# A change to a kernel

A Trainium2 kernel in raw Bass. Each change is traced through the code before it is run; then its result is given, and at the end why.

## The inputs

From the reference program:

~~~python
D_MODEL = 2048
BATCH = 1
SEQ = 256
DEPTH = 1
HEAD_DIM = 128
D_MIX = D_MODEL
N_MIX_HEADS = D_MIX // HEAD_DIM
N_GMLP_GROUPS = N_MIX_HEADS // 4
N_RET_HEADS = (N_MIX_HEADS - N_GMLP_GROUPS) // 2
N_MLA_HEADS = N_MIX_HEADS - N_GMLP_GROUPS - N_RET_HEADS
RET_WIDTH = N_RET_HEADS * HEAD_DIM
MLA_WIDTH = N_MLA_HEADS * HEAD_DIM
GMLP_WIDTH = N_GMLP_GROUPS * HEAD_DIM
Q_LORA_RANK = D_MODEL // 4
KV_LORA_RANK = 512
QK_NOPE_DIM = 128
QK_ROPE_DIM = 64
V_HEAD_DIM = HEAD_DIM
QK_HEAD_DIM = QK_NOPE_DIM + QK_ROPE_DIM
CHUNK = 128
BLOCK_Q = 128
D_FF = ((8 * D_MODEL // 3 + 255) // 256) * 256
ROPE_BASE = 10000.0
EPS = 1e-6
IN_SIZES = [RET_WIDTH, RET_WIDTH, RET_WIDTH, RET_WIDTH,
            Q_LORA_RANK, KV_LORA_RANK, QK_ROPE_DIM,
            GMLP_WIDTH, GMLP_WIDTH]
IN_SPLITS = [int(s) for s in np.cumsum(IN_SIZES)[:-1]]
D_IN = int(sum(IN_SIZES))
kernel_name = "hybrid_retention_mla_gmlp_swiglu"
_drawn_inputs = setup_inputs
def setup_inputs(seed: int = 0) -> dict:
    key = jax.random.key(seed)
    ks = jax.random.split(key, 20)
    f32 = jnp.float32
    def w(k, shape, fan_in):
        return jax.random.normal(k, shape, f32) * (fan_in ** -0.5)
    def gain(k, shape):
        return 1.0 + 0.02 * jax.random.normal(k, shape, f32)
    L = DEPTH
    tri = jnp.tril(jnp.ones((CHUNK, CHUNK), f32))
    w_s = jax.random.normal(ks[10], (L, N_GMLP_GROUPS, CHUNK, CHUNK), f32) * (CHUNK ** -0.5) * tri
    return {
        "x": jax.random.normal(ks[0], (BATCH, SEQ, D_MODEL), f32),
        "positions": jnp.broadcast_to(jnp.arange(SEQ, dtype=jnp.int32), (BATCH, SEQ)),
        "attn_norm": gain(ks[1], (L, D_MODEL)),
        "w_in": w(ks[2], (L, D_MODEL, D_IN), D_MODEL),
        "mla_q_norm": gain(ks[3], (L, Q_LORA_RANK)),
        "w_uq": w(ks[4], (L, Q_LORA_RANK, N_MLA_HEADS * QK_HEAD_DIM), Q_LORA_RANK),
        "mla_kv_norm": gain(ks[5], (L, KV_LORA_RANK)),
        "w_ukv": w(ks[6], (L, KV_LORA_RANK, N_MLA_HEADS * (QK_NOPE_DIM + V_HEAD_DIM)), KV_LORA_RANK),
        "gmlp_v_norm": gain(ks[7], (L, GMLP_WIDTH)),
        "gmlp_w_s": w_s,
        "gmlp_b_s": 1.0 + 0.02 * jax.random.normal(ks[11], (L, N_GMLP_GROUPS, CHUNK), f32),
        "mix_norm": gain(ks[12], (L, D_MIX)),
        "w_out": w(ks[13], (L, D_MIX, D_MODEL), D_MIX),
        "ffn_norm": gain(ks[14], (L, D_MODEL)),
        "w_gate": w(ks[15], (L, D_MODEL, D_FF), D_MODEL),
        "w_up": w(ks[16], (L, D_MODEL, D_FF), D_MODEL),
        "w_down": w(ks[17], (L, D_FF, D_MODEL), D_FF),
        "final_norm": gain(ks[18], (D_MODEL,)),
    }
def setup_inputs(seed=0):
    import zlib
    import numpy as np
    out = dict(_drawn_inputs(seed))
    spreads = {}
    factors = {'mla_q_norm': 6.444,
     'mla_kv_norm': 4.258,
     'gmlp_v_norm': 8.0,
     'gmlp_b_s': 8.0,
     'mix_norm': 4.099,
     'ffn_norm': 4.75,
     'final_norm': 2.828}
    for name, (base, spread) in spreads.items():
        noise = np.random.default_rng([zlib.crc32(name.encode()), seed]).standard_normal(out[name].shape)
        drawn = base * np.exp(spread * noise) if base else spread * noise
        out[name] = __import__('jax').numpy.asarray(drawn.astype(out[name].dtype))
    for name, factor in factors.items():
        out[name] = (out[name] * factor).astype(out[name].dtype)
    return out
~~~

## The kernel

This version passes the check below. Parts that the changes do not touch are left out, as marked.

~~~python
from contextlib import ExitStack
import numpy as np
import concourse.bass as bass
from concourse import mybir
F32 = mybir.dt.float32
F32R = mybir.dt.float32r
I32 = mybir.dt.int32
ACT = mybir.ActivationFunctionType
ALU = mybir.AluOpType
AX = mybir.AxisListType
P = 128
TOK = 2
D = 2048
KT = D // P
COLS = 512
KC = 4
RING = 4
AHEAD = 3
# ... lines 19 to 21 left out
D_FF = 5632
FS = D_FF // COLS
HKT = D_FF // P
# ... lines 25 to 31 left out
FF0 = 66
FB = KT // 2
DN0 = FF0 + FS * FB
# ... lines 35 to 40 stand in the diff
OUT_ORDER = [(0, 0), (1, 0), (0, 1), (1, 1), (0, 2), (1, 2), (0, 3), (1, 3)] + [
    (s, g) for s in (2, 3) for g in range(4)]
READERS = {"rt": "a", "rs": "v", "ro": "a", "cq": "av", "ck": "av", "pt": "a",
# ... lines 44 to 74 left out
    return sum(engine in READERS[u[0]] for u in ORDER[:n + 1])
def build(nc, t):
    with ExitStack() as ctx:
        base = (nc.sbuf_base + 31) // 32 * 32
        def at(name, offset, shape, dt=F32):
            return nc.alloc_sbuf_tensor_at(name, [P, *shape], dt, offset=base + offset)
        def sem(name):
            return ctx.enter_context(nc.semaphore(name))
        K = 1024
        raw = [at(f"raw{i}", 8 * K * i, [KC, COLS]) for i in range(RING)]
        w_lo = [at(f"w_lo{i}", 8 * K * i, [KC, COLS], F32R) for i in range(RING)]
        w_hi = [at(f"w_hi{i}", 32 * K + 8 * K * i, [KC, COLS], F32R) for i in range(RING)]
        t_sum = [at(f"t_sum{i}", 64 * K + 8 * K * i, [4, COLS]) for i in range(2)]
        t_lo = [at(f"t_lo{i}", 64 * K + 8 * K * i, [4, COLS], F32R) for i in range(2)]
        t_hi = [at(f"t_hi{i}", 80 * K + 8 * K * i, [4, COLS], F32R) for i in range(2)]
        xin = at("xin", 96 * K, [TOK, D])
# ... lines 91 to 94 left out
        for p in range(FB):
            blocks = [7, P] if p in SUMS else [2, 2 * P]
            size = 4 * blocks[0] * blocks[1]
            xp_hi.append(at(f"xp_hi{p}", offset, blocks, F32R))
            xp_lo.append(at(f"xp_lo{p}", offset + size, blocks, F32R))
            offset += 2 * size
        H0 = 153 * K
        assert offset <= H0
        hid = at("hid", H0, [HKT, 2 * P])
# ... lines 104 to 111 stand in the diff
        cqT_hi, cqT_lo = at("cqT_hi", H0 + 12 * K, [4, 2 * P], F32R), at("cqT_lo", H0 + 28 * K, [4, 2 * P], F32R)
        Z0 = 64 * K
        z_ret = at("z_ret", Z0, [TOK, 3072])
# ... lines 115 to 147 left out
        cos_r = at("cos_r", SG, [TOK, P])
        sin_r = at("sin_r", SG + 1 * K, [TOK, P])
        cos_m = at("cos_m", SG + 2 * K, [TOK, PE_W])
# ... lines 151 to 158 stand in the diff
        gcols = at("gcols", SM + 1024, [G_ROWS])
        inv = at("inv", SM + 1280, [96])
        S = at("stats", SM + 1664, [192])
        pos_i = at("pos_i", SM + 2432, [TOK], I32)
        assert base + SM + 2464 <= nc.sbuf_usable_end
# ... lines 164 to 169 left out
        eps, pos_f = stat(1), stat(TOK)
        smax, nmax, psums, rinv = stat(2), stat(2), stat(2), stat(6)
        ss_x2, ss_x3 = stat(8), stat(8)
        class Norm:
            def __init__(self, name, n):
                self.ss, self.rms, self.r = stat(n), stat(n), stat(n)
                self.squared = sem(f"{name}_squared")
                self.summed = sem(f"{name}_summed")
                self.rooted = sem(f"{name}_rooted")
                self.ready = sem(f"{name}_rstd")
        nx, ncq, nck, nx2, nx3 = (Norm(n, TOK) for n in ("x", "cq", "ck", "x2", "x3"))
# ... lines 181 to 183 left out
        ps = ctx.enter_context(nc.psum_tensor("ps", [P, 8, 512], F32))
        bank = [ps[:, i, :] for i in range(8)]
# ... lines 186 to 188 left out
        raw_in = [sem(f"raw_in{i}") for i in range(4)]
        half_in = [sem("half_in0"), sem("half_in1")]
        half_hi, half_lo, warm_set = sem("half_hi"), sem("half_lo"), sem("warm_set")
        hi_ready, lo_ready = sem("hi_ready"), sem("lo_ready")
        chunk_used = sem("chunk_used")
        xT_in = [sem(f"xT_in{i}") for i in range(4)]
        x_in = [sem("x_in0"), sem("x_in1")]
        xT_hi_made, xT_made = sem("xT_hi_made"), sem("xT_made")
        gains_in, ident_in, consts_in, causal_in, pos_in = (
            sem(n) for n in ("gains_in", "ident_in", "consts_in", "causal_in", "pos_in"))
        ws_in, vgain_in, fnorm_in = sem("ws_in"), sem("vgain_in"), sem("fnorm_in")
        eps_set = sem("eps_set")
        unit_filled = sem("unit_filled")
        unit_act, unit_dve = sem("unit_act"), sem("unit_dve")
        acc_done, acc_free = sem("acc_done"), sem("acc_free")
        first_free = sem("first_free")
        xs_filled, xs_sum, xs_hi, xs_made = sem("xs_filled"), sem("xs_sum"), sem("xs_hi"), sem("xs_made")
        sum_step, tops_hi = sem("sum_step"), sem("tops_hi")
        mix_done, mix_first, mix_step = sem("mix_done"), sem("mix_first"), sem("mix_step")
# ... lines 208 to 215 stand in the diff
        pool_step, dve_step = sem("pool_step"), sem("dve_step")
        rotated, silu_g, ret_ready = sem("rotated"), sem("silu_g"), sem("ret_ready")
        cq_scaled, ck_scaled = sem("cq_scaled"), sem("ck_scaled")
        kpe_put, pe_rotated = sem("kpe_put"), sem("pe_rotated")
        masked, exped, inverted = sem("masked"), sem("exped"), sem("inverted")
        ws_masked, gv_ready, gm_sum = sem("ws_masked"), sem("gv_ready"), sem("gm_sum")
        mla_ready, gm_ready = sem("mla_ready"), sem("gm_ready")
        gained, scaled_act, scaled_dve = sem("gained"), sem("scaled_act"), sem("scaled_dve")
        table_set, out_done = sem("table_set"), sem("out_done")
        ACC_C, ACC_G, ACC_O = 10, 16, 20
        DONE_C, DONE_G, DONE_O = 6, 9, 11
        x_v = t["x"].rearrange("b (t p) c -> p (b t) c", p=P)
# ... lines 228 to 234 stand in the diff
                return C_W[(n - C0) // 4]
            return 384 if UQ0 <= n < UKV0 else COLS
        block = ctx.enter_context(nc.Block())
        @block.sync
        def _(sp):
            def load(n, slot, src):
                sp.wait_ge(chunk_used, n - (RING - 1))
                k, c = src.shape[1], src.shape[2]
                sp.dma_start(raw[slot][:, 0:k, 0:c], src).then_inc(raw_in[slot], 16)
            for n in range(4):
                sp.dma_start(xT_raw[:, 4 * n:4 * n + 4, :], xT_v[:, 4 * n:4 * n + 4, :]).then_inc(xT_in[n], 16)
                if n < 2:
                    sp.dma_start(raw[n][:, 0:2, :], w["w_in"][:, 4 * n:4 * n + 2, 0:COLS]).then_inc(half_in[n], 16)
                    sp.dma_start(raw[n][:, 2:4, :], w["w_in"][:, 4 * n + 2:4 * n + 4, 0:COLS]).then_inc(raw_in[n], 16)
                else:
                    sp.dma_start(raw[n][:], w["w_in"][:, 4 * n:4 * n + 4, 0:COLS]).then_inc(raw_in[n], 16)
            with sp.Fori(1, 6) as i:
                col = sp.snap(i * COLS)
# ... lines 253 to 260 left out
            for n in range(UKV0, G0):
                load(n, n % 4, w["w_ukv"][:, :, (n - UKV0) * 512:(n - UKV0 + 1) * 512])
            for n in range(G0, O0):
                s, p = divmod(n - G0, 4)
                c = (GV_BASE, GU_BASE)[s]
                load(n, n % 4, w["w_in"][:, 4 * p:4 * p + 4, c:c + COLS])
            for n in range(O0, FF0):
                s, g = OUT_ORDER[n - O0]
                load(n, n % 4, w["w_out"][:, 4 * g:4 * g + 4, s * COLS:(s + 1) * COLS])
            def load_rows(n, slot, src):
                sp.wait_ge(chunk_used, n - (RING - 1))
                sp.dma_start(raw[slot][:].rearrange("p a b -> p (a b)").unsqueeze(1), src).then_inc(raw_in[slot], 16)
            with sp.Fori(0, FS) as i:
                for p in range(FB):
# ... lines 275 to 281 stand in the diff
            sp.wait_ge(out_done, 16 * 2 * TOK)
        @block.gpsimd
        def _(pool):
# ... lines 285 to 295 left out
            parts, rest = [], 2.0 * np.pi
# ... lines 297 to 321 left out
        def _(act):
# ... lines 323 to 497 left out
            def prep_hi(i, q, parts="bt"):
                slot, p = (FF0 + q) % 4, q % FB
# ... lines 500 to 504 left out
                s, done = SUMS.index(p), SUMS.index(p) + NS * (q // FB)
# ... lines 506 to 512 left out
            for n in range(G0, FF0):
# ... lines 514 to 552 left out
                if n == G0 + 4:
                    act.wait_ge(acc_free, ACC_G + 2)
                    nc.scalar.activation(sq_g[:], z_gv[:], ACT.Square).then_inc(ngv.squared, 1)
                    root(ngv, 1, P)
                if n == G0 + 7:
                    act.wait_ge(unit_act, read_by("a", INDEX[("mo", MH - 1)]))
                    nc.scalar.activation(sq_mla, y_mla[:], ACT.Square).then_inc(nmla.squared, 1)
                if n == O0 + 1:
                    act.wait_ge(gm_sum, GH)
                    nc.scalar.activation(sq_g[:], z_gu[:], ACT.Square).then_inc(ngm.squared, 1)
                    root(ngm, 1, P)
                if n in x2_step:
                    s = x2_step[n]
                    for b in range(TOK):
                        act.wait_ge(acc_free, ACC_O + 2 * s + b + 1)
                        if s + b:
                            act.wait_ge(nx2.squared, 2 * s + b)
                        nc.scalar.activation(sq_g[:, 0, :], xin[:, b, s * COLS:(s + 1) * COLS], ACT.Square,
                                             accum_out=ss_x2[:, b * 4 + s:b * 4 + s + 1]).then_inc(nx2.squared, 1)
            def keep_hidden(i, banks):
                for u in range(2):
# ... lines 574 to 586 stand in the diff
                        for j, u in enumerate(UNITS[FF0]):
                            act.wait_ge(unit_filled, INDEX[u] + 1)
                            split_pair_hi(u, late_bank[j])
                        prep_hi(i, 2, "t")
                    elif p == 0:
                        keep_hidden(i, (3, 3))
                    if p == 4:
                        act.wait_ge(mix_done, i * 2 + 1)
                        if not first:
                            act.wait_ge(mixed, i * 2)
                        nc.scalar.activation(mix[:, 0, :], bank[4], ACT.Copy).then_inc(mix_first, 1)
                    if p == FB - 1:
                        if first:
                            act.wait_ge(nx2.ready, 1)
                        for b in range(TOK):
                            act.wait_ge(ffn_done, i * 3 + (2 * b + 1))
# ... lines 603 to 609 stand in the diff
                        root(nx2, 1, D)
            ffn(0, first=True)
# ... lines 612 to 640 stand in the diff
                act.dma_start(out_v[:, b, 0:ACT_OUT], cols).then_inc(out_done, 16)
        @block.vector
        def _(dve):
# ... lines 644 to 649 left out
            def low(n, k=KC, c=COLS):
                dve.wait_ge(hi_ready, n + 1)
                nc.vector.tensor_tensor(w_lo[n % 4][:, 0:k, 0:c], raw[n % 4][:, 0:k, 0:c],
                                        w_hi[n % 4][:, 0:k, 0:c].bitcast(F32), ALU.subtract).then_inc(lo_ready, 1)
            def low_at(i, body, n, k=KC):
                dve.wait_ge(hi_ready, i * body + (n + 1))
                nc.vector.tensor_tensor(w_lo[n % 4][:, 0:k, :], raw[n % 4][:, 0:k, :],
                                        w_hi[n % 4][:, 0:k, :].bitcast(F32), ALU.subtract).then_inc(lo_ready, 1)
# ... lines 658 to 806 left out
            def prep_lo(i, q, parts="sl"):
                n, slot, p = FF0 + q, (FF0 + q) % 4, q % FB
# ... lines 809 to 813 left out
                s, done = SUMS.index(p) % 2, SUMS.index(p) + NS * (q // FB)
                t1, t3, t2, t4 = (t_sum[s][:, j, :] for j in range(4))
                b12, b22, b21 = raw[slot][:, 0, :], raw[slot][:, 2, :], raw[slot][:, 3, :]
# ... lines 817 to 834 left out
            for n in range(G0, FF0):
                if n in out_step:
                    s = out_step[n]
                    dve.wait_ge(acc_done, DONE_O + s + 1)
                    for b in range(TOK):
                        if b:
                            dve.wait_ge(chunk_used, n + 1)
                        cols = xin[:, b, s * COLS:(s + 1) * COLS]
# ... lines 843 to 856 left out
                for u in UNITS.get(n, []):
# ... lines 858 to 871 left out
                    elif kind == "gs":
# ... lines 873 to 875 left out
                        for j in range(2):
                            g = 2 * h + j
                            cols = z_gu[:, :, g * P:(g + 1) * P]
# ... lines 879 to 896 left out
                if n == G0 + 6:
                    dve.wait_ge(vgain_in, 16)
                    nc.vector.tensor_tensor(z_gv[:], z_gv[:], vgain.unsqueeze(1).to_broadcast([P, TOK, COLS]),
                                            ALU.mult).then_inc(gv_ready, 1)
# ... lines 901 to 907 left out
            def mix_sums(i):
                u3_u4, v = mix[:, 1:3, :], mix[:, 3, :]
                dve.wait_ge(mix_first, i + 1)
                dve.wait_ge(mix_done, i * 2 + 2)
                nc.vector.tensor_tensor(v, mix[:, 0, :], bank[5], ALU.subtract).then_inc(mix_step, 1)
                dve.wait_ge(mix_step, i * 3 + 1)
                nc.vector.tensor_tensor(u3_u4, ps[:, 6:8, :], v.unsqueeze(1).to_broadcast([P, 2, COLS]),
# ... lines 915 to 937 stand in the diff
                        for j, u in enumerate(UNITS[FF0]):
                            dve.wait_ge(unit_filled, INDEX[u] + 1)
                            split_pair_lo(u, late_bank[j])
# ... lines 941 to 949 stand in the diff
                            if b == 0:
                                dve.wait_ge(ffn_done, i * 3 + 2)
                            else:
                                dve.wait_ge(chunk_used, i * FB + (FF0 + FB))
                            nc.vector.scalar_tensor_tensor(out=gate[:, b, :], in0=bank[2 + b],
# ... lines 955 to 961 stand in the diff
                        dve.wait_ge(nx2.squared, 8)
                        nc.vector.tensor_reduce(nx2.ss, ss_x2.rearrange("p (t s) -> p t s", t=TOK), AX.X,
                                                ALU.add).then_inc(nx2.summed, 1)
                        invert(nx2)
            ffn(0, first=True)
# ... lines 967 to 1003 stand in the diff
        def _(pe_):
            def product(out, hi, lo, w_h, w_l, start, stop):
                nc.tensor.matmul(out, hi, w_h, start=start, stop=False)
                nc.tensor.matmul(out, hi, w_l, start=False, stop=False)
                return nc.tensor.matmul(out, lo, w_h, start=False, stop=stop)
            def rows(n, b, src_hi, src_lo, kts, banks, start, stop, width=COLS, first=0):
                cols = slice(b * P, (b + 1) * P)
                for j, k in enumerate(kts):
                    mm = product(bank[banks + b][:, 0:width], src_hi[:, k, cols], src_lo[:, k, cols],
                                 w_hi[n % 4][:, first + j, 0:width], w_lo[n % 4][:, first + j, 0:width],
                                 start and j == 0, stop and j == len(kts) - 1)
                return mm
            def chunk(n, src_hi, src_lo, kts, banks, start, stop, width=COLS, free=None, i=0, body=0, done=None):
                pe_.wait_ge(lo_ready, i * body + (n + 1))
# ... lines 1018 to 1037 left out
            def turn_tiles(b, src, kt):
                for k in range(2):
                    for tb in range(TOK):
                        mm = turn(b[:, k * 256 + tb * P:k * 256 + (tb + 1) * P], src[:, tb, (kt + k) * P:(kt + k + 1) * P])
                return mm
# ... lines 1043 to 1152 left out
            for n in range(UQ0, G0):
# ... lines 1154 to 1166 left out
                for h in range(2):
                    cols = slice(h * head_w, h * head_w + P)
# ... lines 1169 to 1174 left out
                for b in range(TOK):
                    toks = slice(b * P, (b + 1) * P)
                    for k in range(4):
                        parts = [m[:, k, 0:2 * head_w].rearrange("p (h c) -> p h c", h=2)[:, :, off:off + rest] for m in (hi, lo)]
# ... lines 1179 to 1195 left out
            def group(out, x_hi, x_lo, w_h, w_l, start, stop, resumed=False):
                n = 3 * len(x_hi)
                for j in range(len(x_hi)):
                    for m, (x, wt) in enumerate(((x_hi[j], w_h[j]), (x_hi[j], w_l[j]), (x_lo[j], w_h[j]))):
                        mm = nc.tensor.matmul(out, x, wt, start=start and j + m == 0, stop=stop and 3 * j + m == n - 1,
                                              skip_group_check=resumed)
                return mm
            def hidden_turn(i, u):
                if u == 0:
                    pe_.wait_ge(hid_made, i * 2)
                else:
                    pe_.wait_ge(hid_kept, i * 2 - 1)
                turn_tiles(bank[3], gate, 2 * u).then_inc(turned, 1)
# ... lines 1209 to 1212 left out
            def sums_chunk(i, p, first, late=False):
                slot, s = (FF0 + p) % 4, SUMS.index(p)
                start, stop = s == 0, s == NS - 1
                bare = {"b11": 1, "b22": 2, "b21": 3}
                tops = {"t1": 0, "t3": 1, "t2": 2, "t4": 3}
# ... lines 1218 to 1227 left out
                for out, x, right in products[6:] if late else products[:6] if first and start else products:
# ... lines 1229 to 1239 left out
                    if right in bare:
                        j, hi, lo = bare[right], w_hi[slot], w_lo[slot]
                    else:
                        j, hi, lo = tops[right], t_hi[s % 2], t_lo[s % 2]
# ... lines 1244 to 1249 left out
            def plain_chunk(i, p, first):
                slot = (FF0 + p) % 4
                if first:
                    after(unit_dve, "v", ("xt2", p))
                sides = ((0, 0), (1, 0), (0, 1), (1, 1)) if p in (5, 6) else ((0, 0), (0, 1), (1, 0), (1, 1))
                for g, (b, up) in enumerate(sides):
# ... lines 1256 to 1262 left out
                    toks = slice(b * P, (b + 1) * P)
                    cols = (1, 3) if not up else (0, 2)
# ... lines 1265 to 1267 left out
                    if p == 5 and g == 1:
                        mm.then_inc(part_done, 1)
                    if p == FB - 1 and g < 3:
                        mm.then_inc(ffn_done, 1)
                mm.then_inc(chunk_used, 1)
            def ffn(i, first=False):
                for p in range(FB):
                    pe_.wait_ge(lo_ready, i * FB + (FF0 + p + 1))
# ... lines 1276 to 1278 left out
                        plain_chunk(i, p, first)
                    if p == 0 and not first:
                        hidden_turn(i, 0)
# ... lines 1282 to 1341 stand in the diff
    log_gamma = np.log1p(-np.exp2(-5.0 - np.arange(RH, dtype=np.float64)))
    rel = i[None, :] - i[:, None]
    near = np.where(rel >= 0, np.exp(log_gamma[:, None, None] * np.maximum(rel, 0.0)), 0.0)
    far = np.exp(log_gamma[:, None, None] * (rel + P))
    decay = np.concatenate([near, far], axis=2).transpose(1, 0, 2) * P ** -0.5
    return {
        "inv": np.broadcast_to(inv.astype(np.float32), (P, 96)).copy(),
        "ident": np.eye(P, dtype=np.float32),
        "decay": decay.astype(np.float32).copy(),
        "causal": np.where(i[None, :] <= i[:, None], 0.0, -1e30).astype(np.float32),
    }
# ... lines 1353 to 1359 stand in the diff
    from concourse.bass_utils import run_bass_kernel_spmd as _run
    nc = _bacc.Bacc("TRN2", target_bir_lowering=False, num_devices=1,
                    dynamic_dma_scratch_size=1024)
    arrays, t = {}, {}
    laid = {
# ... lines 1365 to 1370 stand in the diff
        a = np.ascontiguousarray(a)
        arrays[f"in_{name}"] = a
        t[name] = nc.dram_tensor(f"in_{name}", a.shape, mybir.dt.from_np(a.dtype), kind="ExternalInput").ap()
    t["out"] = nc.dram_tensor("out_0", (1, TOK * P, D), F32, kind="ExternalOutput").ap()
# ... lines 1375 to 1377 left out
~~~

## The check

Each version is built for the chip and then run in the instruction-level simulator with its race detector on. The run must end, and the outputs must be finite and agree with the reference within bounds. A version can fail by a data race, a semaphore race, a deadlock, NaN or inf, wrong values, a read of memory that it has not written, or a refusal by the build. The simulator fills memory that was never written with NaN and refuses most reads of bytes that still belong to an earlier tile.

## Change 1, to the kernel above

~~~diff
--- before.py
+++ after.py
@@ -35,6 +35,9 @@
 N_CHUNKS = DN0 + HKT
 SUMS = (0, 2, 4)
 NS = len(SUMS)
+DQ = HKT // 2
+DSUMS = (0, 4, 8, 12, 16)
+DNS = len(DSUMS)
 ACT_OUT = 768
 C_BASE, GU_BASE, GV_BASE = 3072, 4160, 4672
 C_W = [512, 288, 288]
@@ -104,8 +107,9 @@
         mix = at("mix", H0 + 44 * K, [4, COLS])
         gate = at("gate", H0 + 52 * K, [TOK, COLS])
         xf = at("xf", H0 + 56 * K, [8, P])
-        dx_hi = [at(f"dx_hi{i}", H0 + 56 * K + 2 * K * i, [2 * P], F32R) for i in range(RING)]
-        dx_lo = [at(f"dx_lo{i}", H0 + 57 * K + 2 * K * i, [2 * P], F32R) for i in range(RING)]
+        xo_hi = [at(f"xo_hi{i}", 112 * K + 8 * K * i, [8, P], F32R) for i in range(RING)]
+        xo_lo = [at(f"xo_lo{i}", 116 * K + 8 * K * i, [8, P], F32R) for i in range(RING)]
+        sf = at("sf", 144 * K, [4, P])
         yT_hi = at("yT_hi", H0, [KT, 2 * P], F32R)
         yT_lo = at("yT_lo", H0 + 16 * K, [KT, 2 * P], F32R)
         ckT_hi, ckT_lo = at("ckT_hi", H0 + 8 * K, [4, 2 * P], F32R), at("ckT_lo", H0 + 24 * K, [4, 2 * P], F32R)
@@ -151,8 +155,8 @@
         sin_m = at("sin_m", SG + 2 * K + 512, [TOK, PE_W])
         warm = at("warm", SG, [COLS], mybir.dt.bfloat16)
         sq_g = at("sq_g", SG, [TOK, COLS])
-        fnorm = at("fnorm", 112 * K, [D])
-        junk_f = at("junk_f", 120 * K, [TOK, 4, COLS])
+        fnorm = at("fnorm", H0 + 56 * K, [D])
+        junk_f = at("junk_f", H0 + 52 * K, [TOK, COLS])
         SM = H0 + 64 * K
         ident = at("ident", SM, [P])
         causal = at("causal", SM + 512, [P])
@@ -208,8 +212,8 @@
         part_done, mixed = sem("part_done"), sem("mixed")
         ffn_done, gate_set, hid_made = sem("ffn_done"), sem("gate_set"), sem("hid_made")
         turned, hid_kept = sem("turned"), sem("hid_kept")
-        dx_split, dx_made = sem("dx_split"), sem("dx_made")
-        res_done, res_added = sem("res_done"), sem("res_added")
+        xo_split, xo_step, xo_made = sem("xo_split"), sem("xo_step"), sem("xo_made")
+        res_step = sem("res_step")
         down_done = sem("down_done")
         proj_done, proj_free = sem("proj_done"), sem("proj_free")
         angles, sines, trig = sem("angles"), sem("sines"), sem("trig")
@@ -228,7 +232,8 @@
         xT_v = t["xT"].rearrange("(k p) n -> p k n", p=P)
         out_v = t["out"].rearrange("b (t p) c -> p (b t) c", p=P)
         w = {n: t[n].rearrange("l (k p) n -> p (l k) n", p=P)
-             for n in ("w_in", "w_uq", "w_ukv", "w_out", "w_down")}
+             for n in ("w_in", "w_uq", "w_ukv", "w_out")}
+        w_dn = t["w_dn"].rearrange("(a p) c -> p a c", p=P)
         w_gu = t["w_gu"].rearrange("(a p) c -> p a c", p=P)
         def width(n):
             if C0 <= n < UQ0:
@@ -275,7 +280,7 @@
                     load_rows(i * FB + (FF0 + p), (FF0 + p) % 4, w_gu[:, bass.ds(i * FB + p, 1), :])
             with sp.Fori(0, HKT // 4) as i:
                 for p in range(4):
-                    load_rows(i * 4 + (DN0 + p), (DN0 + p) % 4, w["w_down"][:, bass.ds(i * 4 + p, 1), :])
+                    load_rows(i * 4 + (DN0 + p), (DN0 + p) % 4, w_dn[:, bass.ds(i * 4 + p, 1), :])
             for b in range(TOK):
                 sp.wait_ge(scaled_dve, b + 1)
                 sp.dma_start(out_v[:, b, ACT_OUT:D], xin[:, b, ACT_OUT:D]).then_inc(out_done, 16)
@@ -574,13 +579,22 @@
                     act.wait_ge(turned, i * 2 + (u - 1))
                     nc.scalar.activation(hid[:, bass.ds(i * 4 + (2 * u - 4), 2), :].rearrange("p a b -> p (a b)"),
                                          bank[banks[u]], ACT.Copy).then_inc(hid_kept, 1)
-            def down_hi(i, k):
-                n = DN0 + k
-                act.wait_ge(raw_in[n % 4], i * 16 + 16 * (n // 4 + 1))
-                nc.scalar.activation(w_hi[n % 4][:], raw[n % 4][:], ACT.Copy).then_inc(hi_ready, 1)
-                act.wait_ge(hid_kept, 2 * FS if k >= HKT - 4 else 2 * FS - 2)
-                nc.scalar.activation(dx_hi[k % 4][:], hid[:, bass.ds(i * 4 + k, 1), :].rearrange("p a b -> p (a b)"),
-                                     ACT.Copy).then_inc(dx_split, 1)
+            def down_sums_before(m):
+                return sum(d % DQ in DSUMS for d in range(m))
+            def down_hi(m):
+                n, q, slot = DN0 + m, m % DQ, (DN0 + m) % 4
+                act.wait_ge(raw_in[slot], 16 * (n // 4 + 1))
+                blocks = slice(1, 4) if q in DSUMS else slice(0, 4)
+                nc.scalar.activation(w_hi[slot][:, blocks, :], raw[slot][:, blocks, :], ACT.Copy).then_inc(hi_ready, 1)
+                act.wait_ge(hid_kept, 2 * FS if q >= DQ - 2 else 2 * FS - 2)
+                nc.scalar.activation(xo_hi[m % 4][:, 0:4, :].rearrange("p a b -> p (a b)"),
+                                     hid[:, 2 * q:2 * q + 2, :].rearrange("p a b -> p (a b)"), ACT.Copy).then_inc(xo_split, 1)
+                if q in DSUMS:
+                    s = down_sums_before(m)
+                    act.wait_ge(sum_step, 3 * (NS * FS + s + 1))
+                    nc.scalar.activation(t_hi[s % 2][:], t_sum[s % 2][:], ACT.Copy).then_inc(tops_hi, 1)
+                    act.wait_ge(xo_step, 3 * (s + 1))
+                    nc.scalar.activation(xo_hi[m % 4][:, 4:8, :], sf[:], ACT.Copy).then_inc(xo_split, 1)
             def ffn(i, first=False, last=False):
                 for p in range(FB):
                     if p == 0 and first:
@@ -603,7 +617,7 @@
                             nc.scalar.activation(gate[:, b, :], bank[b], ACT.Silu,
                                                  scale=nx2.r[:, b:b + 1]).then_inc(gate_set, 1)
                     if last and p + AHEAD >= FB:
-                        down_hi(0, p + AHEAD - FB)
+                        down_hi(p + AHEAD - FB)
                     else:
                         prep_hi(i, p + AHEAD)
                     if first and p == 0:
@@ -612,29 +626,44 @@
             with act.Fori(1, FS - 1) as i:
                 ffn(i)
             ffn(FS - 1, last=True)
-            for k in range(4):
-                if k == 0:
-                    keep_hidden(FS, (2, 3))
+            nc.scalar.activation(nx3.rms[:, 0:1], eps, ACT.Sqrt).then_inc(table_set, 1)
+            def square_bank(h, b, up):
+                done = 4 * h + 2 * b + up
+                if done == 3:
+                    act.wait_ge(chunk_used, DN0 + DQ)
+                else:
+                    act.wait_ge(down_done, done + (1 if h == 0 else 0))
+                if done >= 2:
+                    act.wait_ge(nx3.squared, done - 1)
+                c = 4 * b + 2 * h + up
+                nc.scalar.activation(junk_f[:, done % 2, :], bank[2 * up + b], ACT.Square,
+                                     accum_out=ss_x3[:, c:c + 1]).then_inc(nx3.squared, 1)
+            for m in range(2 * DQ):
+                h, q = divmod(m, DQ)
+                if m == 0:
+                    keep_hidden(FS, (3, 3))
                     act.wait_ge(chunk_used, DN0)
                     act.dma_start(fnorm[:], t["final_norm"].partition_broadcast(P)).then_inc(fnorm_in, 16)
-                down_hi(0, k + AHEAD)
-            with act.Fori(1, HKT // 4 - 1) as i:
-                for k in range(4):
-                    down_hi(i, k + AHEAD)
-            down_hi(0, HKT - 1)
-            nc.scalar.activation(nx3.rms[:, 0:1], eps, ACT.Sqrt).then_inc(table_set, 1)
+                if q == DSUMS[-1]:
+                    act.wait_ge(mix_done, 2 * (FS + h) + 1)
+                    act.wait_ge(mixed, 2 * (FS + h))
+                    nc.scalar.activation(mix[:, 0, :], bank[4], ACT.Copy).then_inc(mix_first, 1)
+                if m == DQ - 1:
+                    for b in range(TOK):
+                        for up in range(2):
+                            square_bank(0, b, up)
+                if m + AHEAD < 2 * DQ:
+                    down_hi(m + AHEAD)
             for b in range(TOK):
-                for c in range(4):
-                    act.wait_ge(down_done, 4 * b + c + 1)
-                    nc.scalar.activation(junk_f[:, b, c, :], bank[4 - 4 * b + c], ACT.Square,
-                                         accum_out=ss_x3[:, 4 * b + c:4 * b + c + 1]).then_inc(nx3.squared, 1)
+                for up in range(2):
+                    square_bank(1, b, up)
                 act.wait_ge(nx3.summed, b + 1)
                 if b == 0:
                     act.wait_ge(table_set, 2)
                 nc.scalar.activation(nx3.rms[:, b:b + 1], nx3.ss[:, b:b + 1], ACT.Sqrt, bias=eps,
                                      scale=1.0 / D).then_inc(nx3.rooted, 1)
                 act.wait_ge(nx3.ready, b + 1)
-                act.wait_ge(gained, 4 * b + 4)
+                act.wait_ge(gained, 4 + 2 * b + 2)
                 cols = xin[:, b, 0:ACT_OUT]
                 nc.scalar.activation(cols, cols, ACT.Copy, scale=nx3.r[:, b:b + 1]).then_inc(scaled_act, 1)
                 act.wait_ge(scaled_act, b + 1)
@@ -915,23 +944,60 @@
                                         ALU.add).then_inc(mix_step, 1)
                 dve.wait_ge(mix_step, i * 3 + 2)
                 nc.vector.tensor_tensor(v, bank[7], mix[:, 1, :], ALU.add).then_inc(mix_step, 1)
-            def mix_banks(i, half):
+            def mix_banks(i, half, used):
                 if half == 0:
                     dve.wait_ge(part_done, i + 1)
                 else:
-                    dve.wait_ge(chunk_used, i * FB + (FF0 + 6))
+                    dve.wait_ge(chunk_used, used)
                     dve.wait_ge(mix_step, i * 3 + 3)
                 banks = ps[:, 2 * half:2 * half + 2, :]
                 nc.vector.tensor_tensor(banks, banks, mix[:, 2 * half:2 * half + 2, :],
                                         ALU.subtract if half else ALU.add).then_inc(mixed, 1)
-            def down_lo(i, k):
-                n = DN0 + k
-                dve.wait_ge(hi_ready, i * 4 + (n + 1))
-                nc.vector.tensor_tensor(w_lo[n % 4][:], raw[n % 4][:], w_hi[n % 4][:].bitcast(F32),
+            def down_sums_before(m):
+                return sum(d % DQ in DSUMS for d in range(m))
+            def down_lo(m):
+                n, q, slot = DN0 + m, m % DQ, (DN0 + m) % 4
+                x = hid[:, 2 * q:2 * q + 2, :].rearrange("p a (t c) -> p (a t) c", t=TOK)
+                if q not in DSUMS:
+                    dve.wait_ge(hi_ready, n + 1)
+                    nc.vector.tensor_tensor(w_lo[slot][:], raw[slot][:], w_hi[slot][:].bitcast(F32),
+                                            ALU.subtract).then_inc(lo_ready, 1)
+                    dve.wait_ge(xo_split, m + down_sums_before(m) + 1)
+                    nc.vector.tensor_tensor(xo_lo[m % 4][:, 0:4, :], x, xo_hi[m % 4][:, 0:4, :].bitcast(F32),
+                                            ALU.subtract).then_inc(xo_made, 1)
+                    return
+                s = down_sums_before(m)
+                t1, t3, t2, t4 = (t_sum[s % 2][:, j, :] for j in range(4))
+                b12, b22, b21 = raw[slot][:, 0, :], raw[slot][:, 2, :], raw[slot][:, 3, :]
+                before = 3 * (NS * FS + s)
+                dve.wait_ge(raw_in[slot], 16 * (n // 4 + 1))
+                nc.vector.tensor_tensor(t_sum[s % 2][:, 0:2, :], raw[slot][:, 1:3, :],
+                                        b12.unsqueeze(1).to_broadcast([P, 2, COLS]), ALU.add).then_inc(sum_step, 1)
+                dve.wait_ge(sum_step, before + 1)
+                nc.vector.tensor_tensor(t2, t1, b22, ALU.add).then_inc(sum_step, 1)
+                dve.wait_ge(sum_step, before + 2)
+                nc.vector.tensor_tensor(t4, t2, b21, ALU.add).then_inc(sum_step, 1)
+                s3_s1, n2, s4 = sf[:, 0:2, :], sf[:, 2, :], sf[:, 3, :]
+                dve.wait_ge(xo_split, m + s + 1)
+                if s:
+                    dve.wait_ge(xo_made, DSUMS[(s - 1) % DNS] + DQ * ((s - 1) // DNS) + 1)
+                nc.vector.tensor_tensor(s3_s1, x[:, 0:4:3, :], x[:, 1:2, :].to_broadcast([P, 2, P]),
+                                        ALU.subtract).then_inc(xo_step, 1)
+                dve.wait_ge(xo_step, 3 * s + 1)
+                nc.vector.tensor_tensor(n2, sf[:, 1, :], x[:, 0, :], ALU.add).then_inc(xo_step, 1)
+                dve.wait_ge(xo_step, 3 * s + 2)
+                nc.vector.tensor_tensor(s4, x[:, 2, :], n2, ALU.subtract).then_inc(xo_step, 1)
+                dve.wait_ge(sum_step, before + 3)
+                dve.wait_ge(hi_ready, n + 1)
+                nc.vector.tensor_tensor(w_lo[slot][:, 1:4, :], raw[slot][:, 1:4, :], w_hi[slot][:, 1:4, :].bitcast(F32),
+                                        ALU.subtract)
+                nc.vector.tensor_tensor(xo_lo[m % 4][:, 0:4, :], x, xo_hi[m % 4][:, 0:4, :].bitcast(F32), ALU.subtract)
+                dve.wait_ge(tops_hi, NS * FS + s + 1)
+                nc.vector.tensor_tensor(t_lo[s % 2][:], t_sum[s % 2][:], t_hi[s % 2][:].bitcast(F32),
                                         ALU.subtract).then_inc(lo_ready, 1)
-                dve.wait_ge(dx_split, i * 4 + (k + 1))
-                nc.vector.tensor_tensor(dx_lo[k % 4][:], hid[:, bass.ds(i * 4 + k, 1), :].rearrange("p a b -> p (a b)"),
-                                        dx_hi[k % 4][:].bitcast(F32), ALU.subtract).then_inc(dx_made, 1)
+                dve.wait_ge(xo_split, m + s + 2)
+                nc.vector.tensor_tensor(xo_lo[m % 4][:, 4:8, :], sf[:], xo_hi[m % 4][:, 4:8, :].bitcast(F32),
+                                        ALU.subtract).then_inc(xo_made, 1)
             def ffn(i, first=False, last=False):
                 for p in range(FB):
                     if p == 0 and first:
@@ -941,9 +1007,9 @@
                         prep_lo(i, 2, "l")
                     if p == 4:
                         mix_sums(i)
-                        mix_banks(i, 0)
+                        mix_banks(i, 0, None)
                     if p == 5:
-                        mix_banks(i, 1)
+                        mix_banks(i, 1, i * FB + (FF0 + 6))
                     if p == FB - 1:
                         for b in range(TOK):
                             dve.wait_ge(gate_set, i * 2 + (b + 1))
@@ -955,7 +1021,7 @@
                                                            scalar=nx2.r[:, b:b + 1], in1=gate[:, b, :],
                                                            op0=ALU.mult, op1=ALU.mult).then_inc(hid_made, 1)
                     if last and p + AHEAD >= FB:
-                        down_lo(0, p + AHEAD - FB)
+                        down_lo(p + AHEAD - FB)
                     else:
                         prep_lo(i, p + AHEAD)
                     if first and p == 0:
@@ -967,37 +1033,46 @@
             with dve.Fori(1, FS - 1) as i:
                 ffn(i)
             ffn(FS - 1, last=True)
-            def add_residual(b):
-                for c in range(4):
-                    if b + c < 4:
-                        dve.wait_ge(res_done, 4 * b + c + 1)
-                    else:
-                        dve.wait_ge(chunk_used, DN0 + 4)
-                    out = bank[4 - 4 * b + c]
-                    nc.vector.tensor_tensor(out, out, xin[:, b, c * COLS:(c + 1) * COLS], ALU.add).then_inc(res_added, 1)
-            down_lo(0, AHEAD)
-            for k in range(1, 4):
-                if k < 3:
-                    add_residual(k - 1)
-                down_lo(0, k + AHEAD)
-            with dve.Fori(1, HKT // 4 - 1) as i:
-                for k in range(4):
-                    down_lo(i, k + AHEAD)
-            down_lo(0, HKT - 1)
-            dve.wait_ge(fnorm_in, 16)
-            dve.wait_ge(res_added, 8)
+            def residual(h, half):
+                i, col = FS + h, 1024 * h + COLS * half
+                if half == 0:
+                    dve.wait_ge(mix_step, 3 * i + 3)
+                parts = mix[:, 2 * half:2 * half + 2, :]
+                nc.vector.tensor_tensor(parts, parts, xin[:, :, col:col + COLS],
+                                        ALU.subtract if half else ALU.add).then_inc(res_step, 1)
+                dve.wait_ge(res_step, 2 * h + half + 1)
+            def gain_bank(h, b, up):
+                col = 1024 * h + COLS * up
+                nc.vector.tensor_tensor(xin[:, b, col:col + COLS], bank[2 * up + b], fnorm[:, col:col + COLS],
+                                        ALU.mult).then_inc(gained, 1)
+            for m in range(2 * DQ):
+                h, q = divmod(m, DQ)
+                if q == DSUMS[-1]:
+                    mix_sums(FS + h)
+                    residual(h, 0)
+                    mix_banks(FS + h, 0, None)
+                    residual(h, 1)
+                if q == DSUMS[-1] + 1:
+                    mix_banks(FS + h, 1, DN0 + m + 1)
+                if m == DQ - 1:
+                    dve.wait_ge(fnorm_in, 16)
+                    for b in range(TOK):
+                        for up in range(2):
+                            dve.wait_ge(nx3.squared, 2 * b + up + 1)
+                            gain_bank(0, b, up)
+                if m + AHEAD < 2 * DQ:
+                    down_lo(m + AHEAD)
             for b in range(TOK):
-                for c in range(4):
-                    dve.wait_ge(nx3.squared, 4 * b + c + 1)
-                    if c == 3:
+                for up in range(2):
+                    dve.wait_ge(nx3.squared, 4 + 2 * b + up + 1)
+                    if up:
                         nc.vector.tensor_reduce(nx3.ss[:, b:b + 1], ss_x3[:, 4 * b:4 * b + 4], AX.X,
                                                 ALU.add).then_inc(nx3.summed, 1)
-                    cols = slice(c * COLS, (c + 1) * COLS)
-                    nc.vector.tensor_tensor(xin[:, b, cols], bank[4 - 4 * b + c], fnorm[:, cols], ALU.mult).then_inc(gained, 1)
+                    gain_bank(1, b, up)
                 dve.wait_ge(nx3.rooted, b + 1)
                 nc.vector.reciprocal(nx3.r[:, b:b + 1], nx3.rms[:, b:b + 1]).then_inc(nx3.ready, 1)
                 dve.wait_ge(nx3.ready, b + 1)
-                dve.wait_ge(gained, 4 * b + 4)
+                dve.wait_ge(gained, 4 + 2 * b + 2)
                 cols = xin[:, b, ACT_OUT:D]
                 nc.vector.tensor_scalar(cols, cols, nx3.r[:, b:b + 1], None, ALU.mult).then_inc(scaled_dve, 1)
         @block.tensor
@@ -1282,60 +1357,90 @@
             ffn(0, first=True)
             with pe_.Fori(1, FS) as i:
                 ffn(i)
-            def down_group(k, b, c, start=False, stop=False, resumed=True):
-                slot, toks = (DN0 + k) % 4, slice(b * P, (b + 1) * P)
-                return group(bank[4 - 4 * b + c], [dx_hi[k % 4][:, toks]], [dx_lo[k % 4][:, toks]],
-                             [w_hi[slot][:, c, :]], [w_lo[slot][:, c, :]], start, stop, resumed)
-            def down_ready(i, k):
-                pe_.wait_ge(lo_ready, i * 4 + (DN0 + k + 1))
-                pe_.wait_ge(dx_made, i * 4 + (k + 1))
-            pe_.wait_ge(mix_step, 3 * FS)
-            for k in range(2):
-                down_ready(0, k)
-                for c in range(4):
-                    down_group(k, 0, c, start=k == 0, resumed=False)
-                if k == 0:
-                    pe_.wait_ge(hid_made, 2 * FS)
-                    for u in range(2):
-                        turn_tiles(bank[2 + u], gate, 2 * u).then_inc(turned, 1)
-                for c in range(4):
-                    if k == 0 and c >= 2:
-                        pe_.wait_ge(hid_kept, 2 * FS - 3 + c)
-                    mm = down_group(k, 1, c, start=k == 0, resumed=False)
+            def down_sums_before(m):
+                return sum(d % DQ in DSUMS for d in range(m))
+            def down_ready(m):
+                pe_.wait_ge(lo_ready, DN0 + m + 1)
+                pe_.wait_ge(xo_made, m + 1)
+            def down_sums(m):
+                h, q = divmod(m, DQ)
+                slot, s, x_hi, x_lo = (DN0 + m) % 4, down_sums_before(m), xo_hi[m % 4], xo_lo[m % 4]
+                start, stop = q == 0, q == DSUMS[-1]
+                bare = {"b11": 1, "b22": 2, "b21": 3}
+                tops = {"t1": 0, "t3": 1, "t2": 2, "t4": 3}
+                down_ready(m)
+                if start:
+                    pe_.wait_ge(mix_step, 3 * (FS + h))
+                for out, x, right in ((4, 0, "b11"), (5, 6, "t2"), (7, 5, "t1"), (6, 4, "t3"),
+                                      (0, 2, "b21"), (2, 7, "b22"), (1, 3, "t4")):
+                    if start and out < 3:
+                        if h:
+                            pe_.wait_ge(gained, {0: 1, 2: 2, 1: 3}[out])
+                        elif out == 2:
+                            pe_.wait_ge(hid_made, 2 * FS - 1)
+                        else:
+                            pe_.wait_ge(gate_set, 2 * FS - (1 if out == 0 else 0))
+                    if right in bare:
+                        j, hi, lo = bare[right], w_hi[slot], w_lo[slot]
+                    else:
+                        j, hi, lo = tops[right], t_hi[s % 2], t_lo[s % 2]
+                    mm = group(bank[out], [x_hi[:, x, :]], [x_lo[:, x, :]], [hi[:, j, :]], [lo[:, j, :]],
+                               start, stop and out >= 4)
+                    if stop and out in (4, 6):
+                        mm.then_inc(mix_done, 1)
                 mm.then_inc(chunk_used, 1)
-            for k in range(2, 4):
-                down_ready(0, k)
-                for b in range(TOK):
-                    for c in range(4):
-                        if k == 3 and b == 0:
-                            pe_.wait_ge(res_added, c + 1)
-                        mm = down_group(k, b, c, stop=k == b + 2, resumed=k > b + 2)
-                        if k == b + 2 and b + c < 4:
-                            mm.then_inc(res_done, 1)
-                mm.then_inc(chunk_used, 1)
-            with pe_.Fori(1, HKT // 4 - 1) as i:
-                for k in range(4):
-                    down_ready(i, k)
-                    for b in range(TOK):
-                        for c in range(4):
-                            if k == 0 and b == 1:
-                                pe_.wait_ge(res_added, 4 + c + 1)
-                            mm = down_group(k, b, c)
-                    mm.then_inc(chunk_used, 1)
-            early = range(HKT - 4, HKT - 1)
-            for k in early:
-                down_ready(0, k)
-                for c in range(4):
-                    down_group(k, 0, c)
-            for k in early:
-                down_group(k, 1, 0)
-            down_ready(0, HKT - 1)
-            for c in range(4):
-                down_group(HKT - 1, 0, c, stop=True).then_inc(down_done, 1)
-            for c in range(4):
-                for k in early if c else ():
-                    down_group(k, 1, c)
-                down_group(HKT - 1, 1, c, stop=True).then_inc(down_done, 1)
+            def down_plain(m, sides, stop=False):
+                q, slot, x_hi, x_lo = m % DQ, (DN0 + m) % 4, xo_hi[m % 4], xo_lo[m % 4]
+                for b, up in sides:
+                    cols = (1, 3) if not up else (0, 2)
+                    mm = group(bank[2 * up + b], [x_hi[:, 2 * j + b, :] for j in range(2)],
+                               [x_lo[:, 2 * j + b, :] for j in range(2)], [w_hi[slot][:, j, :] for j in cols],
+                               [w_lo[slot][:, j, :] for j in cols], q == 1 and b + up == 2,
+                               stop or q == DSUMS[-1] + 1, resumed=q > DSUMS[-1] + 1)
+                return mm
+            by_half, by_token = ((0, 0), (1, 0), (0, 1), (1, 1)), ((0, 0), (0, 1), (1, 0), (1, 1))
+            for m in range(2 * DQ - 3):
+                h, q = divmod(m, DQ)
+                if q in DSUMS:
+                    down_sums(m)
+                    if m == 0:
+                        hidden_turn(FS, 0)
+                    continue
+                down_ready(m)
+                if q == 1:
+                    down_plain(m, by_token[:1])
+                    if h == 0:
+                        hidden_turn(FS, 1)
+                    down_plain(m, by_token[1:3])
+                    if h == 0:
+                        pe_.wait_ge(hid_kept, 2 * FS)
+                    else:
+                        pe_.wait_ge(gained, 4)
+                    down_plain(m, by_token[3:]).then_inc(chunk_used, 1)
+                elif q == DSUMS[-1] + 1:
+                    down_plain(m, by_half[:2]).then_inc(part_done, 1)
+                    down_plain(m, by_half[2:]).then_inc(chunk_used, 1)
+                elif q == DSUMS[-1] + 2:
+                    pe_.wait_ge(mixed, 2 * (FS + h) + 1)
+                    down_plain(m, by_half[:2])
+                    pe_.wait_ge(mixed, 2 * (FS + h) + 2)
+                    down_plain(m, by_half[2:]).then_inc(chunk_used, 1)
+                elif q == DQ - 1:
+                    for side in by_token[:3]:
+                        down_plain(m, (side,), stop=True).then_inc(down_done, 1)
+                    down_plain(m, by_token[3:], stop=True).then_inc(chunk_used, 1)
+                else:
+                    down_plain(m, by_token).then_inc(chunk_used, 1)
+            last = range(2 * DQ - 3, 2 * DQ)
+            for m in last[:2]:
+                down_ready(m)
+                down_plain(m, by_token[:3])
+            down_ready(last[2])
+            for side in by_token[:3]:
+                down_plain(last[2], (side,), stop=True).then_inc(down_done, 1)
+            for m in last[:2]:
+                down_plain(m, by_token[3:])
+            down_plain(last[2], by_token[3:], stop=True).then_inc(down_done, 1)
 def consts():
     inv = np.concatenate([1.0 / 10000.0 ** (np.arange(0, d, 2, dtype=np.float64) / d) for d in (P, PE_W)])
     i = np.arange(P, dtype=np.float64)
@@ -1353,7 +1458,10 @@
 def gate_up_blocks(gate, up):
     halves = [np.asarray(m)[0].reshape(FB, 2, P, FS, COLS) for m in (up, gate)]
     return np.stack(halves, 4).transpose(3, 0, 2, 1, 4, 5).reshape(FS * FB * P, 4 * COLS)
-_INS = ["x", "positions", "w_in", "w_uq", "w_ukv", "gmlp_v_norm", "w_out", "w_down", "final_norm"]
+def half_blocks(w):
+    v = np.asarray(w)[0].reshape(DQ, 2, P, 2, 2, COLS)
+    return v[..., ::-1, :].transpose(3, 0, 2, 1, 4, 5).reshape(2 * DQ * P, 4 * COLS)
+_INS = ["x", "positions", "w_in", "w_uq", "w_ukv", "gmlp_v_norm", "w_out", "final_norm"]
 _GAINS = ["attn_norm", "mla_q_norm", "mla_kv_norm", "mix_norm", "ffn_norm", "gmlp_b_s"]
 def kernel(**inputs):
     import concourse.bacc as _bacc
@@ -1365,6 +1473,7 @@
         "xT": np.asarray(inputs["x"]).reshape(TOK * P, D).T,
         "gains": np.concatenate([np.asarray(inputs[n]).reshape(-1, P) for n in _GAINS]).T,
         "w_sT": np.asarray(inputs["gmlp_w_s"])[0].transpose(2, 0, 1),
+        "w_dn": half_blocks(inputs["w_down"]),
         "w_gu": gate_up_blocks(inputs["w_gate"], inputs["w_up"]),
     }
     for name, a in [(n, inputs[n]) for n in _INS] + list(laid.items()) + list(consts().items()):
~~~

### Trace

1. Hunks in order.
 - Constants DQ=22, DSUMS=(0,4,8,12,16), DNS=5.
 - SBUF: dx_hi/dx_lo go; xo_hi, xo_lo (112K to 144K) and sf (144K) arrive.
 - fnorm moves to H0+56K, junk_f to H0+52K and shrinks.
 - Semaphores dx_*, res_done, res_added go; xo_split, xo_step, xo_made, res_step arrive.
 - w_down becomes w_dn through half_blocks; sync loads follow.
 - ACT: down_hi is rewritten, square_bank is new, the tail is unrolled over m=0..43.
 - DVE: mix_banks takes `used`; down_lo is rewritten; residual and gain_bank are new; the tail is unrolled.
 - PE: down_group goes; down_sums and down_plain use banks 0..7.
 - Host: layout and `_INS`.

2. SBUF around the new tiles. With K=1024, xin is [2,2048] fp32 at 96K, so it ends at 112K. xp is sized in the printed loop: p in SUMS takes 2·4·7·128=7168 bytes, the others 2·4·2·256=4096. The total is 3·7168+5·4096=41984 bytes, which is 41K. `H0 = 153 * K` and `assert offset <= H0` put the start at 112K or lower. The line that sets the start is left out; 80K to 96K is t_hi and 96K to 112K is xin, both live during the FFN, so the start is 112K and the loop ends exactly at 153K. The map is: p0 112–119, p1 119–123, p2 123–130, p3 130–134, p4 134–141, p5 141–145, p6 145–149, p7 149–153. In p6, xp_hi[6] is 145–147K.

3. Which xp tiles do the new tiles cover? xo slot 0 (112–120K) covers p0 and the start of p1. Slot 1 (120–128K) covers p1 and p2. Slot 2 (128–136K) covers p2, p3 and p4. Slot 3 (136–144K) covers p4 and p5. sf is [4,128] fp32, 2048 bytes, 144–146K: sf[:,0:2] lies on xp_lo[5], and sf[:,2] and sf[:,3] lie on xp_hi[6][:,0,:]. Who orders each?

4. Early writes. In ffn(FS-1, last), `p + AHEAD >= FB` holds at p=5, 6, 7, giving m=0, 1, 2. The first ACT write of xo_hi[0] waits raw_in for n=DN0, and the load behind it waits `chunk_used, n - (RING - 1)` = DN0-3. The last FFN chunks are DN0-8..DN0-1, so that count means p0..p4 are used. Slot 0 is safe. For m=1 the load needs DN0-2 (p5 used) and for m=2 it needs DN0-1 (p6 used); both slots touch only p1..p4. For m=3 the load needs DN0, so slot 3 is safe too.

5. sf at m=0. DVE at p=5 of the last FFN runs `mix_banks(i, 1, i * FB + (FF0 + 6))`, whose chunk_used wait covers p0..p5, and then down_lo(0). Its writes of sf[:,0:2] therefore follow the reads of xp_lo[5]. The next write is `nc.vector.tensor_tensor(n2, sf[:, 1, :], x[:, 0, :], ALU.add)` at 145–145.5K, then s4 at 145.5–146K. Has PE finished chunk p6 by then?

6. Every wait in down_lo(0) up to s4:
 - raw_in for DN0: chunk_used DN0-3, so p4.
 - sum_step 3·NS·FS+1 and +2: DVE's own increments.
 - xo_split >= 1: ACT's first copy, which waits raw_in and hid_kept 2·FS-2. That is the previous block's hidden turn, kept at p=0.
 - xo_step 1 and 2: DVE's own.

 ACT's own order before down_hi(0) goes through the p=4 copy of bank 4, which waits mix_done, given during chunk p4. None of these implies chunk_used >= DN0-1, the count after p6.

7. The other direction: does PE's p6 finish first by some route? PE begins chunk p6 only after `lo_ready, i * FB + (FF0 + p + 1)`, and p5's increment precedes p6 in its program. The mixed waits inside plain_chunk are partly left out; whatever they are, they delay PE until DVE's mix_banks, and that places p6 beside or after down_lo(0). PE's completion of p6 is signalled by chunk_used DN0-1, which DVE first meets, through raw_in, at down_lo(2). So PE reads xp_hi[6] block 0 as stationary operand while DVE writes n2 and s4 into the same bytes with nothing between them. The Trainium skill's architecture overview says engines run in parallel and synchronize only through semaphores, so unsynced access to the same memory is a real hazard. If DVE lands first, the FFN product of p6 also uses wrong x.

8. PSUM, briefly. down_sums writes banks 4, 5, 7, 6 after `mix_step, 3 * (FS + h)`, meaning mix_sums has read 5, 6 and 7 and, through its wait for mix_first, ACT has copied bank 4. At m=0, bank 0 waits gate_set 2·FS-1, bank 2 waits hid_made 2·FS-1, bank 1 waits gate_set 2·FS; ACT or DVE has read each. Bank 3 first takes `hidden_turn(FS, 0)` behind its hid_made 2·FS wait. At h=1 the gained values 1, 2, 3, 4 free banks 0, 2, 1, 3 in the order of gain_bank(0,0,0), (0,0,1), (0,1,0), (0,1,1). Accumulation closes at q=16 for 4..7 and q=17 for 0..3; q>17 uses resumed.

9. Counts. xo_split gains one per m plus one per sum: before m it is m + down_sums_before(m), matching `m + s + 1` and `m + s + 2`. xo_made gives one per m, so PE's m+1 holds. mix_step runs to 3·(FS+2) over two halves. mix_done gives two per q=16. down_done gives 3 at h=0 and 4 at h=1; square_bank waits 1, 2, 3 and then 4..7, and done==3 uses chunk_used DN0+22. These agree.

10. Deadlock on m=0: ACT needs sum_step and xo_step from DVE, while DVE needs only xo_split 1, which ACT gives earlier in down_hi(0). DVE's later wait on tops_hi follows xo_step 3. PE's m=0 needs lo_ready DN0+1 after that. keep_hidden(FS) comes at ACT m=0, after down_hi(2); q>=20 is prepared later. No cycle appears.

11. fnorm (209–217K) lies over xf and whatever stands up to SM at 217K; its load waits chunk_used DN0. The line defining SG is left out. junk_f reuses gate (4096 bytes), first written after down_done 1, behind PE's turns of gate. Both close.

12. Legality: the sf and xo operands are fp32 or F32R in SBUF with all 128 partitions; mix against xin and PSUM against SBUF give VectorE at most one PSUM input. `half_blocks` gives rows (half, pair, P) and four 512 blocks with up first, which fits slots b12, b11, b22, b21. No refusal follows from these lines.

13. Weighing. The one fault is sf's upper half over xp_hi[6]: no wait orders DVE's first n2 and s4 with PE's chunk p6. The missing order exists on every schedule, so the race detector should report it before any output is compared. Wrong values would be the second symptom. The main uncertainty is the unseen xp start, which the assert and the neighbouring tiles fix at 112K. The forecast is a data race in SBUF.

Verdict before the run: it fails with a data race (chance of passing: 10 in 100).

### Result

The version failed with a data race.

~~~text
RaceCondition: Single-core race (core 0)
WRITE(sf_99) without proper synchronization with prior op READ(xp_hi6_83) which is PE instruction #4017, but this WRITE is only synchronized with PE instructions through #4003.
Prior Instruction I-4875 :  PE Matmult out=[dt.float32@ps_set+1024:[[4096, 128], [1, 512]]] in=[dt.float32r@w_lo0_53_set:[[2048, 128], [1, 512]], dt.float32r@xp_hi6_83_set:[[512, 128], [1, 128]]] start_tensor_calc=False stop_tensor_calc=False tile_size=(128, 128) tile_position=(0, 0) 
Current Instruction I-2091 : DVE TensorTensor wait:S[xo_step]>=1 out=[dt.float32@sf_99_set+256:[[512, 128], [1, 128]]] in=[dt.float32@sf_99_set+128:[[512, 128], [1, 128]], dt.float32@hid_87_set:[[11264, 128], [1, 128]]] op=AluOpType.add  update:S[xo_step]++1
~~~

## Trying a fix

Trace step 7 found this fault. The message's write to sf_99 at +256 elements, waiting only for xo_step 1, is n2 in down_lo(0); the read of xp_hi6_83 is chunk p6's matmul, PE #4017, while DVE is ordered only through #4003. The first sf pass must wait for p6, count DN0 - 1.

~~~diff
--- before.py
+++ after.py
@@ -982,4 +982,6 @@
                 if s:
                     dve.wait_ge(xo_made, DSUMS[(s - 1) % DNS] + DQ * ((s - 1) // DNS) + 1)
+                else:
+                    dve.wait_ge(chunk_used, DN0 - 1)
                 nc.vector.tensor_tensor(s3_s1, x[:, 0:4:3, :], x[:, 1:2, :].to_broadcast([P, 2, P]),
                                         ALU.subtract).then_inc(xo_step, 1)
~~~

The new wait puts both n2 and s4 after every read of xp_hi[6]; the same PE later counts p7, after the counted increments. A cycle looks unlikely: lo_ready for p6 and both mixed increments precede down_lo(0) in DVE's order, and ACT, which waits for xo_step, has already split p6 and p7. Later sf writes follow anyway. The remaining risk is a second fault in the rewritten tail or over the unseen SG region. Chance of passing: 82 in 100.

The patched version passed the check.

The run confirms that the wait for `chunk_used` at DN0 - 1 closes the race and brings no deadlock; the patched version was not run on a chip. The try's argument against a cycle rests partly on left-out lines of `prep_hi`, `prep_lo` and `plain_chunk`; the run bears out its result. The patch cures the fault and keeps the whole change. It gives up the overlap of the rest of `down_lo(0)` with chunk p6. It also holds the first write, `s3_s1`, which chunk p5's count already covered; a wait just before `n2` would do.

## Why change 1 failed

The deciding rule is in the Trainium skill's architecture overview: engines order only through semaphores, and unsynced access to the same memory is a real hazard. A chip could thus feed p6 wrong x (not run).

Before the change no such tile lay at 144K: `dx_hi` and `dx_lo` stood at H0 + 56K and above, clear of the `xp` tiles.

The trace in hindsight. Steps 5 and 6 decided it: they followed DVE from the p5 wait to the n2 write and listed the waits before it.

Step 7 is false in one place: DVE "first meets, through raw_in, at down_lo(2)" the end of p6. In the p=7 block, before `down_lo(2)`, DVE already waits gate_set, which follows p7's `ffn_done`, and then `chunk_used, i * FB + (FF0 + FB)`, which is DN0. That is still after `down_lo(0)`, so the finding stands.

Step 2 inferred the start of the xp tiles, as its line is left out; the race that the run reported between `sf` and `xp_hi[6]` bears the overlap out. The pass of the patched version supports steps 8 to 12 in the simulator only.

To carry over. When a new tile is laid over bytes that earlier work may still read, compute its byte range per block and find, for each write, what orders it after the last reader of those bytes, for instance a wait of its own, or one made earlier that reaches it.
